# A change to a kernel

A Trainium2 kernel in raw Bass. Each change is traced through the code before it is run; then its result is given, and at the end why.

## The inputs

From the reference program:

~~~python
D_MODEL = 1024
BATCH = 1
SEQ = 512
DEPTH = 1
CTX_LEN = 256
GRID_W = 64
ATTN_HEADS = 8
ATTN_KV_HEADS = 2
ATTN_GROUP = ATTN_HEADS // ATTN_KV_HEADS
HEAD_DIM = 128
ROPE_AXIS_DIM = HEAD_DIM // 2
ROPE_THETA = 10000.0
Q_BLOCK = 128
GDN_HEADS = 8
GDN_DK = 128
GDN_DV = 128
GDN_CHUNK = 64
SHORT_CONV = 3
D_FF = 2816
FFN_CONV = 3
NORM_EPS = 1e-6
ATTN_Q_W = ATTN_HEADS * HEAD_DIM
ATTN_KV_W = ATTN_KV_HEADS * HEAD_DIM
GDN_QK_W = GDN_HEADS * GDN_DK
GDN_V_W = GDN_HEADS * GDN_DV
GDN_CONV_W = 2 * GDN_QK_W + GDN_V_W
IN_SPLITS = (ATTN_KV_W, ATTN_KV_W, GDN_CONV_W, 2 * GDN_HEADS, 2 * GDN_HEADS, ATTN_Q_W, GDN_V_W, 2 * D_MODEL)
CTX_COLS = 2 * ATTN_KV_W + GDN_CONV_W + 4 * GDN_HEADS
IN_COLS = CTX_COLS + ATTN_Q_W + GDN_V_W + 2 * D_MODEL
DEPTH_2 = 2
CHUNK = 64
D_MIX = D_MODEL
POOL_WIDTH = D_MIX // 4
DIFF_WIDTH = D_MIX // 2
GLA_WIDTH = D_MIX // 4
POOL_WINDOWS = (2, 4, 8, 16)
POOL_GROUPS = len(POOL_WINDOWS)
POOL_GDIM = POOL_WIDTH // POOL_GROUPS
EPS = 1e-6
def setup_inputs(seed=0):
    out = dict(first_inputs(seed))
    for name, value in second_inputs(seed + 1).items():
        if name != "x":
            out[name + "_2"] = value
    return out
def setup_inputs(seed=0):
    import zlib
    import numpy as np
    out = dict(_drawn_inputs(seed))
    spreads = {}
    factors = {'q_norm_w': 8.0,
     'k_norm_w': 8.0,
     'gdn_norm_w': 5.855,
     'ffn_conv_b': 4.752,
     'diff_lq2_2': 5.708,
     'gla_b_gate_2': 3.51,
     'gla_norm_g_2': 3.23}
    for name, (base, spread) in spreads.items():
        noise = np.random.default_rng([zlib.crc32(name.encode()), seed]).standard_normal(out[name].shape)
        drawn = base * np.exp(spread * noise) if base else spread * noise
        out[name] = jnp.asarray(drawn.astype(out[name].dtype))
    for name, factor in factors.items():
        out[name] = (out[name] * factor).astype(out[name].dtype)
    return out
~~~

## The kernel

This version passes the check below. Parts that the changes do not touch are left out, as marked.

~~~python
from contextlib import ExitStack, nullcontext
import concourse.bass as bass
import numpy as np
from concourse import mybir
F32 = mybir.dt.float32
F32R = mybir.dt.float32r
ALU = mybir.AluOpType
ACT = mybir.ActivationFunctionType
AX_X = mybir.AxisListType.X
P = 128
D = 1024
KD = D // P
LAT, CTX = 512, 256
TOK = LAT + CTX
TT, TL = TOK // P, LAT // P
EPS = 1e-6
HD = 128
HEADS, KV_HEADS = 8, 2
GROUP = HEADS // KV_HEADS
# ... lines 20 to 39 left out
    at = 0
# ... lines 41 to 50 left out
    at = 0
# ... lines 52 to 113 left out
    def at(self, n):
        return self.sem, self.base + n
def build(nc, t_vecs, t_mats, t_tabs, t_rope, t_x, t_w, out):
    with ExitStack() as top:
        signals = {}
        def sig(name):
            if name not in signals:
                signals[name] = Signal(top.enter_context(nc.semaphore(name)))
            return signals[name]
        joint = []
        def stage_block():
            return nullcontext(joint[-1]) if joint else nc.Block()
# ... lines 126 to 129 left out
        def sb(ctx, name, *shape):
            taken[name] = taken.get(name, 0) + 1
            name = name if taken[name] == 1 else f"{name}_{taken[name]}"
            return ctx.enter_context(nc.sbuf_tensor(name, [P, *shape], F32))
        def sbr(ctx, name, *shape):
            taken[name] = taken.get(name, 0) + 1
            name = name if taken[name] == 1 else f"{name}_{taken[name]}"
            return ctx.enter_context(nc.sbuf_tensor(name, [P, *shape], F32R))
        def far_pair(ctx, name, *shape):
            taken[name] = taken.get(name, 0) + 1
            return tuple(ctx.enter_context(nc.sbuf_tensor(f"{name}_{part}{taken[name]}", [P, *shape], F32R, side="right"))
# ... lines 141 to 148 left out
        ps = top.enter_context(nc.psum_tensor("ps", [P, 8, 512], F32))
# ... lines 150 to 155 left out
        def add(name, split=True):
# ... lines 157 to 176 left out
        loaded = [top.enter_context(nc.semaphore(f"unit_loaded{s}")) for s in range(RING)]
        unit_used, hi_ok, lo_ok = sig("unit_used"), sig("w_hi_made"), sig("w_lo_made")
        at = {"issued": 0, "used": 0, "hi": 0, "lo": 0}
        def stream_weights(sp, n_stage, ahead=RING, beyond=0):
            at["stage_end"] = unit_used.base + max(n_stage, 1) - (0 if ahead else 1) + beyond
            last = min(at["used"] + n_stage + ahead, len(units))
            for n in range(at["issued"], last):
# ... lines 184 to 186 left out
                elif m >= 0:
                    sp.wait_ge(lo_ok.sem, n_split[m] + 1)
# ... lines 189 to 203 left out
        def split_lo(dve, j):
            for n, slot, width in ready_to_split("lo", j):
# ... lines 206 to 208 left out
                nc.vector.tensor_tensor(w_lo[:, slot, 0:width], ring[:, n % RING, 0:width],
                                        as_f32(w_hi[:, slot, 0:width]), ALU.subtract).then_inc(*lo_ok.one())
        def unit(pe):
# ... lines 212 to 216 left out
            pe.wait_ge(lo_ok.sem, n_split[n] + 1)
# ... lines 218 to 440 left out
        def stage_attn_inputs(h, xn, q, kk, vtok, spare):
            evac = sig("gemm_evac")
            h_hi, h_whole, h_low = sig("norm_hi"), sig("norm_scaled"), sig("norm_low")
            parts = ((0, LAT), (LAT, TOK))
            rope_in, sq_ok, ss_ok, root_ok = sig("rope_in"), sig("qk_sq"), sig("qk_ss"), sig("qk_root")
            rs_ok, n_ok, rot_ok = sig("qk_rstd"), sig("qk_normed"), sig("qk_rot")
            cos_ok, sin_ok, done = sig("qk_cos"), sig("qk_sin"), sig("qk_done")
            items = [(kk[:, i, :], TOK, "k_norm") for i in range(KV_HEADS)] + \
                    [(q[:, i, :], LAT, "q_norm") for i in range(HEADS)]
            n_items = len(items)
            with ExitStack() as s:
# ... lines 452 to 456 left out
                with stage_block() as block:
# ... lines 458 to 528 left out
                    def _(dve):
                        def h_low_part(k):
                            dve.wait_ge(*h_whole.at(2 * k + 2))
# ... lines 532 to 535 left out
                        for k in range(KD):
                            if k > 1:
                                dve.wait_ge(*h_low.at(k - 1))
                            for p, (a, b) in enumerate(parts):
                                nc.vector.tensor_scalar(whole[:, k % 2, a:b], xn[:, k, a:b], mod[:, KD + k, p:p + 1],
                                                        mod[:, k, p:p + 1], ALU.mult, ALU.add).then_inc(*h_whole.one())
# ... lines 542 to 575 left out
                            nc.gpsimd.tensor_tensor(x, x, t1[:, i % 2, :], ALU.add).then_inc(*done.one())
            stage_end()
        def stage_attention(q, kk, vtok, pt, spill):
            s_ok, max_ok, nmax_ok, exp_ok, rinv_ok = (sig("score_done"), sig("max_done"), sig("nmax_done"),
                                                      sig("exp_done"), sig("rinv_done"))
            p_ok, t_ok, tev, pv_ok, o_ok = (sig("prob_done"), sig("probT_done"), sig("probT_evac"),
                                            sig("pv_done"), sig("pv_evac"))
            spilled = [sig("attn_spilled0"), sig("attn_spilled1")]
            n_items = HEADS * TL
            scale = HD ** -0.5
            with ExitStack() as s:
                pr = sb(s, "probs", 2, TOK)
                o = sb(s, "attn_out", 2, LAT)
                mx = sb(s, "row_max", n_items)
                nmx = sb(s, "neg_max", n_items)
                rsum = sb(s, "row_sum", n_items)
                rinv = sb(s, "row_inv", n_items)
                pt_bank = ps[:, 4:6, :].rearrange("p b n -> p (b n)")
                with stage_block() as block:
                    @block.sync
                    def _(sp):
                        stream_weights(sp, 0)
# ... lines 598 to 605 stand in the diff
                            h, t = divmod(i, TL)
                            if i > 1:
                                pe.wait_ge(*exp_ok.at(i - 1))
                            for a, b in ((0, LAT), (LAT, TOK)):
                                mm = nc.tensor.matmul(pair(i % 2)[:, a:b], q[:, h, t * P:(t + 1) * P],
                                                      kk[:, h // GROUP, a:b], start=True, stop=True)
                            mm.then_inc(*s_ok.one())
                        scores(0)
                        scores(1)
                        for i in range(n_items):
                            h, t = divmod(i, TL)
                            if i + 2 < n_items:
                                scores(i + 2)
                            pe.wait_ge(*p_ok.at(i + 1))
                            if i > 0:
                                pe.wait_ge(*tev.at(i))
                            for k in range(TT):
                                mm = nc.tensor.transpose(pt_bank[:, k * P:(k + 1) * P],
                                                         pr[:, i % 2, k * P:(k + 1) * P], ident)
                            mm.then_inc(*t_ok.one())
                            if t == TL - 1:
                                pe.wait_ge(*tev.at(i + 1))
# ... lines 628 to 654 left out
                    def _(act):
# ... lines 656 to 663 left out
                        for i in range(n_items):
# ... lines 665 to 672 left out
                            if t == TL - 1:
                                act.wait_ge(*pv_ok.at(h + 1))
                                if h >= 2:
                                    act.wait_ge(*spilled[h % 2].at(16 * (h // 2)))
# ... lines 677 to 679 left out
        def stage_gdn_inputs(h, q, kk, v, beta, log_a, spare, spill):
            sq_ok, ss_ok, root_ok, rs_ok, scaled = (sig("qk_sq"), sig("qk_ss"), sig("qk_root"),
                                                    sig("qk_rstd"), sig("qk_normed"))
            sq, root = (spare[:].rearrange("p t n -> p (t n)")[:, a * 2 * TOK:(a + 1) * 2 * TOK]
                        .rearrange("p (b n) -> p b n", b=2) for a in range(2))
            evac, taps, conv_ok, silu_ok = (sig("gemm_evac"), sig("conv_tap"), sig("conv_done"),
                                            sig("silu_done"))
            pad_ok, ga_ok, gd_ok = sig("pad_zero"), sig("gate_act"), sig("gate_dve")
            spilled, whole_ok = [sig("h_spilled0"), sig("h_spilled1")], sig("h_whole")
            dst = [q[:, i, :] for i in range(GH)] + [kk[:, i, :] for i in range(GH)] + \
                  [v[:, i, :] for i in range(GH)]
            n_items = len(dst)
            n_unit = 2 * GH
            def width(i):
                return LAT if i < GH else TOK
            wide = TOK + 4
            c0 = LAT + 3
            with ExitStack() as s:
                cb = sb(s, "conv_in", 2, wide)
                cv = sb(s, "conv_out", 2, wide)
                gt = sb(s, "gate_tmp", 6, 96)
                hw = sb(s, "h_whole_buf", 2, LAT)
                gate_rows = sb(s, "gate_rows", TOK)
                gate_evac, gate_t = sig("gate_evac"), sig("gate_turned")
                with stage_block() as block:
                    @block.sync
                    def _(sp):
                        stream_weights(sp, n_items + 1, ahead=0)
                        for k in range(KD):
                            sp.wait_ge(*whole_ok.at(k + 1))
                            sp.dma_start(spill[k], hw[:, k % 2, :]).then_inc(*spilled[k % 2].dma())
                        for c in range(2):
# ... lines 712 to 717 stand in the diff
                                pool.wait_ge(*spilled[k % 2].at(16 * (k // 2)))
                            nc.gpsimd.tensor_tensor(hw[:, k % 2, :], as_f32(h[0][:, k, 0:LAT]),
                                                    as_f32(h[1][:, k, 0:LAT]), ALU.add).then_inc(*whole_ok.one())
# ... lines 721 to 726 stand in the diff
                        mm.then_inc(*unit_used.one())
                        for n in range(n_items):
                            w = unit(pe)
                            if n > 2:
                                pe.wait_ge(*evac.at(n - 2))
                            product(pe, w, h, pair(n % 3), width(n)).then_inc(*unit_used.one())
                            if n == 0:
                                pe.wait_ge(*gate_evac.at(1))
                                for t in range(TT):
                                    mm = nc.tensor.transpose(ps[:, 7, t * 32:(t + 1) * 32],
                                                             gate_rows[0:32, t * P:(t + 1) * P], ident[0:32, 0:32])
                                mm.then_inc(*gate_t.one())
                            i = n - 2
                            if 0 <= i < n_unit:
# ... lines 741 to 746 stand in the diff
                                    if a < b:
                                        mm = nc.tensor.matmul(pair(3)[:, a:b], ones, sq[:, i % 2, a:b],
                                                              start=True, stop=True)
                                mm.then_inc(*ss_ok.one())
                    @block.scalar
                    def _(act):
                        split_hi(act, 2)
                        act.wait_ge(*unit_used.at(1))
                        nc.scalar.copy(gate_rows[0:32, :], pair(2)[0:32, 0:TOK]).then_inc(*gate_evac.one())
                        act.wait_ge(*gate_t.at(1))
                        raw = ps[:, 7, 0:192].rearrange("p (t s c) -> p s t c", s=2, c=16)
                        gv = [gt[:, i, :].rearrange("p (t c) -> p t c", c=16) for i in range(6)]
                        nc.scalar.activation(beta[:].rearrange("p d t h -> p t d h"),
                                             raw[:, 0].rearrange("p t (d h) -> p t d h", d=2),
                                             ACT.Sigmoid).then_inc(*ga_ok.one())
                        act.wait_ge(*gd_ok.at(2))
                        nc.scalar.activation(gt[:, 2, :], gt[:, 1, :], ACT.Exp, scale=-1.0).then_inc(*ga_ok.one())
                        nc.scalar.activation(gt[:, 5, 0:16], vec("a_log", 0, 16), ACT.Exp).then_inc(*ga_ok.one())
                        act.wait_ge(*ga_ok.at(3))
                        nc.scalar.activation(gt[:, 3, :], gt[:, 2, :], ACT.Ln, bias=1.0).then_inc(*ga_ok.one())
                        act.wait_ge(*pad_ok.at(1))
                        def silu(n):
# ... lines 769 to 849 left out
        def stage_gdn(q, kk, v, beta, log_a, o_tok):
# ... lines 851 to 862 left out
            dY1, dU1, dT1, dY, dU, dT = (S1("dve_y1"), S1("dve_u1"), S1("dve_t1"), S1("dve_y"), S1("dve_u"),
# ... lines 864 to 874 left out
            G, STEPS, CS = 4, TT, CTX // P
# ... lines 876 to 878 left out
            def ahead(n):
                return 0 < n <= CS
            def n_of(t, g):
                return G * t + g + 1
            def d_of(n, d):
                return 2 * n + d + 1
# ... lines 885 to 888 left out
            def pieces():
                for s in range((STEPS + 1) * PIECES + LAG):
                    for d in range(2):
                        n, k = divmod(s - LAG * d, PIECES)
                        if 0 <= n <= STEPS:
# ... lines 894 to 898 left out
            with ExitStack() as s:
                buf = {n: sb(s, "gdn_" + n, G, QUAD * P) for n in ("E", "U", "kd", "bv", "X", "St", "Pt", "O")}
# ... lines 901 to 932 left out
                def rest_groups(j):
                    return (N_REST - 2, N_REST - 1) if j == N_REST else (j - 2,)
                def rest_bank(j):
                    return own(rest_g(j))
                def col(a, t, g):
                    d, h0, tile = g // 2, QUAD * (g % 2), order[g // 2][t]
                    return a[:, d, tile, h0:h0 + QUAD].unsqueeze(2).to_broadcast([P, QUAD, P])
                def one_col(a, t, g, h):
                    d = g // 2
                    i = QUAD * (g % 2) + h
                    return a[:, d, order[d][t], i:i + 1]
                def facs(i):
                    return fac[:, i, :].rearrange("p (d t h) -> p d t h", d=2, h=GH)
                def rows(m):
                    return m.unsqueeze(1).to_broadcast([P, QUAD, P])
                def chunk(x, t, g, h):
                    c = order[g // 2][t] * P
                    return x[:, QUAD * (g % 2) + h, c:c + P]
                def block_rows(i):
                    return slice(B32 * i, B32 * (i + 1))
                def half_rows(a):
                    return slice(a, a + H64)
# ... lines 955 to 960 stand in the diff
                            sp.dma_start(o_tok[:, i % 4, :], rest[i]).then_inc(*rest_in[i % 4].dma())
                        sp.wait_ge(*pD.at(n_of(STEPS - 1, G - 1)))
                        sp.wait_ge(*pY5.at(d_of(STEPS - 1, 1)))
                        stream_weights(sp, 0)
                    @block.gpsimd
                    def _(pool):
                        def decay_operand(n, g):
                            nc.gpsimd.tensor_tensor(by_head(au(g)), rows(tab("gt" if g < 2 else "lt")),
                                                    col(log_a, n, g), ALU.mult).then_inc(*lAu.one())
                        def beta_decay(n, g):
                            pool.wait_ge(*aE.at(n_of(n, g)))
                            if n > 0:
                                pool.wait_ge(*pY5.at(d_of(n - 1, g // 2)))
                            nc.gpsimd.tensor_tensor(by_head(nn(g)), Bh("E", g), col(beta, n, g),
                                                    ALU.mult).then_inc(*lE.one())
                        def scale_state(t, g):
                            if t >= CS:
                                pool.wait_ge(*pO1.at(n_of(t - CS, g)))
                            else:
                                pool.wait_ge(*pKS.at(n_of(t, g)))
                            if t > 0:
                                pool.wait_ge(*dS.at(n_of(t - 1, g)))
                            nc.gpsimd.tensor_tensor(Bh("St", g), Bh("St", g), col(facs(2), t, g),
                                                    ALU.mult).then_inc(*lSt.one())
                        def add_out(t, g):
                            tile, h0 = order[g // 2][t], QUAD * (g % 2)
                            dst = o_tok[:, tile, h0 * P:(h0 + QUAD) * P]
                            pool.wait_ge(*dO2.at(n_of(t - CS, g)))
# ... lines 989 to 1005 stand in the diff
                                pool.wait_ge(*zero_ok.at(3))
                                pool.wait_ge(*exp_ok.at(1))
                            elif k == 1 and n == 3 and d == 0:
                                pool.wait_ge(*rest_used.at(2 * N_REST))
                                nc.gpsimd.memset(o_tok[:], 0.0).then_inc(*zero_ok.one())
                                pool.wait_ge(*zero_ok.at(4))
                            elif k in (4, 5) and 0 <= t < STEPS - 1:
                                if k == 4 and n < STEPS:
                                    pool.wait_ge(*dU1.at(d_of(n, d)))
                                scale_state(t, (a, b)[k - 4])
                            elif k == 6 and n + 1 < STEPS:
                                for g in (a, b):
                                    pool.wait_ge(*pD.at(n_of(n, g)))
                                    decay_operand(n + 1, g)
                            elif k in (11, 12) and t >= CS:
                                add_out(t, (a, b)[k - 11])
                    @block.scalar
                    def _(act):
                        act.wait_ge(*sums_ok.at(1))
                        nc.scalar.activation(fac[:].rearrange("p a b -> p (a b)"), ps[:, 7, 0:6 * TT * GH],
                                             ACT.Exp).then_inc(*exp_ok.one())
                        act.wait_ge(*be_ok.at(1))
                        def decay_factor(n, g):
                            act.wait_ge(*pD.at(n_of(n, g)))
                            if n > CS:
                                act.wait_ge(*pPT.at(n_of(n - 1 - CS, g)))
                            elif n > 0:
                                act.wait_ge(*lE.at(n_of(n - 1, g)))
                            nc.scalar.activation(B("E", g), own(g) if ahead(n) else aux(g), ACT.Exp).then_inc(*aE.one())
                        def scaled_ks(t, g):
                            act.wait_ge(*pKS.at(n_of(t, g)))
                            for h in range(QUAD):
                                mm = nc.scalar.activation(Bh("X", g)[:, h, :], by_head(own(g))[:, h, :],
                                                          ACT.Copy, scale=one_col(be, t, g, h))
                            mm.then_inc(*aKS.one())
                        def k_decayed(n, g):
                            act.wait_ge(*pKT.at(n_of(n, g)))
                            if n > 0:
                                act.wait_ge(*pS.at(n_of(n - 1, g)))
                            for h in range(QUAD):
                                mm = nc.scalar.activation(Bh("kd", g)[:, h, :], by_head(own(g))[:, h, :],
                                                          ACT.Copy, scale=one_col(facs(1), n, g, h))
                            mm.then_inc(*aKD.one())
                        for n, k, d in pieces():
                            t, a, b = n - 1, 2 * d, 2 * d + 1
                            prepare = n < STEPS
                            if k == 0 and prepare:
                                if n > CS:
                                    decay_factor(n, a)
                                    decay_factor(n, b)
                                elif n == d == 0:
                                    for g in range(G):
                                        decay_factor(0, g)
                                if n > 0:
                                    act.wait_ge(*pU4.at(d_of(n - 1, d)))
                                    act.wait_ge(*aT4.at(d_of(n - 1, d)))
# ... lines 1062 to 1065 left out
                            elif k == 2:
                                if prepare:
                                    act.wait_ge(*dN.at(n_of(n, b)))
                                    if n > 0:
                                        act.wait_ge(*pY4.at(d_of(n - 1, d)))
# ... lines 1071 to 1081 left out
                            elif k == 12 and prepare:
                                if ahead(n + 1):
# ... lines 1084 to 1096 left out
                                if n > 0:
                                    act.wait_ge(*pU5.at(d_of(n - 1, d)))
# ... lines 1099 to 1103 left out
                            elif k == 14 and n < STEPS - 1:
# ... lines 1105 to 1108 left out
                    def _(dve):
# ... lines 1110 to 1159 left out
                        def diagonal_packed(n, d):
                            dve.wait_ge(*dN.at(n_of(n, 2 * d + 1)))
                            if n > 0:
                                dve.wait_ge(*pY4.at(d_of(n - 1, d)))
# ... lines 1164 to 1168 left out
                        def one_off(n, d):
                            m = tab("one_up" if d else "one_lo", 0, B32 // 2).unsqueeze(1)
                            left = joined(tp[:, d, :], 1 - d, 1)
                            dve.wait_ge(*aPk.at(d_of(n, d)))
                            dve.wait_ge(*dPk.at(d_of(n, d)))
# ... lines 1174 to 1177 left out
                            dve.wait_ge(*dY1.at(d_of(n, d)))
                            dve.wait_ge(*aI.at(d_of(n, d)))
                            nc.vector.tensor_tensor(left, left, packed(ysb[:, d, 0:GH * B32 // 2], 1),
                                                    ALU.add).then_inc(*dT1.one())
                            dve.wait_ge(*dT1.at(d_of(n, d)))
                            nc.vector.transpose(up[:, d, :], tp[:, d, :]).then_inc(*dU1.one())
# ... lines 1184 to 1206 left out
                        for n, k, d in pieces():
                            t, a, b = n - 1, 2 * d, 2 * d + 1
                            prepare = n < STEPS
# ... lines 1210 to 1229 left out
                            elif k in (4, 6, 8, 10):
# ... lines 1231 to 1234 left out
                                elif k == 8 and 0 <= t < STEPS - 1:
# ... lines 1236 to 1238 left out
                            elif k in (5, 7, 9, 11):
                                if prepare:
                                    level_u(n, (k - 5) // 2, d)
                                if k == 9 and 0 <= t < STEPS - 1:
# ... lines 1243 to 1245 left out
                            elif k == 12 and prepare:
                                if n >= CS:
                                    decayed_scores(n, a)
                                dve.wait_ge(*pY4.at(d_of(n, d)))
                                nc.vector.tensor_scalar(ysb[:, d, 0:GH * B32], y_bank(d)[:, 0:GH * B32], -1.0, None,
                                                        ALU.mult).then_inc(*dY4.one())
                            elif k == 13 and prepare:
# ... lines 1253 to 1258 left out
                                dve.wait_ge(*pU4.at(d_of(n, d)))
# ... lines 1260 to 1269 left out
                                v_scaled(n, a)
                                v_scaled(n, b)
                            elif k == 14 and prepare:
                                dst = half_rows(halves(d)[0])
                                dve.wait_ge(*pY5.at(d_of(n, d)))
                                nc.vector.tensor_scalar(ysb[dst, d, :], y_bank(d)[dst], -1.0, None,
                                                        ALU.mult).then_inc(*dY5.one())
                            elif k == 15 and prepare:
                                dst, src = halves(d)
                                dve.wait_ge(*pU5.at(d_of(n, d)))
                                nc.vector.tensor_copy(u_all[half_rows(dst), d, :, src:src + H64],
                                                      by_head(u_bank(d)[half_rows(dst)], GH)).then_inc(*dU5.one())
                            if (n, k, d) in rest_at:
                                j = rest_at.index((n, k, d))
                                rest_copy(j)
                                if j > 1:
                                    rest_bias(j)
                            elif (n, k, d) == REST_END:
                                rest_bias(N_REST)
                                dve.wait_ge(*mod_b.at(N_REST))
                                nc.vector.tensor_scalar(mod[:, 4 * KD:5 * KD, :], mod[:, 4 * KD:5 * KD, :], 1.0, None,
                                                        ALU.add).then_inc(*mod_b.one())
# ... lines 1292 to 1297 stand in the diff
                                c = (2 * i + d) * TT * GH
                                mm = nc.tensor.matmul(ps[:, 7, c:c + TT * GH], m, la[:, d, :],
                                                      start=True, stop=True)
                        mm.then_inc(*sums_ok.one())
                        def four(dst, lhs, rhs, done):
                            for h in range(QUAD):
                                mm = nc.tensor.matmul(dst[:, h * P:(h + 1) * P], lhs(h), rhs(h),
                                                      start=True, stop=True)
                            mm.then_inc(*done.one())
                        def four_t(dst, src, done):
                            for h in range(QUAD):
                                mm = nc.tensor.transpose(dst[:, h * P:(h + 1) * P], src(h), ident)
                            mm.then_inc(*done.one())
                        def part(name, g):
                            return lambda h: buf[name][:, g, h * P:(h + 1) * P]
                        def n_block(d, h, rows_, c):
                            return nn(2 * d + h // QUAD)[rows_, (h % QUAD) * P + c.start:(h % QUAD) * P + c.stop]
                        def y_level(n, lev, d):
                            if lev == 0:
                                pe.wait_ge(*dU1.at(d_of(n, d)))
                            else:
                                pe.wait_ge(*dU.at(l_of(n, lev - 1, d)))
# ... lines 1320 to 1327 left out
                        def u_level(n, lev, d):
                            pe.wait_ge(*dY.at(l_of(n, lev, d)))
                            if lev == 0:
                                pe.wait_ge(*dT1.at(d_of(n, d)))
# ... lines 1332 to 1349 left out
                        def u_32(n, d):
                            pe.wait_ge(*dY4.at(d_of(n, d)))
# ... lines 1352 to 1364 left out
                        def y_64(n, d):
                            pe.wait_ge(*aUd.at(d_of(n, d)))
                            pe.wait_ge(*dU4.at(d_of(n, d)))
# ... lines 1368 to 1374 left out
                        def u_64(n, d):
                            pe.wait_ge(*dY5.at(d_of(n, d)))
                            pe.wait_ge(*aT4.at(d_of(n, d)))
# ... lines 1378 to 1386 left out
                        def delta(t, g):
                            pe.wait_ge(*dR.at(n_of(t, g)))
                            pe.wait_ge(*dU5.at(d_of(t, g // 2)))
                            for j in range(REST_0, N_REST):
                                if (t, g) == (rest_at[j][0] - 1, rest_g(j)):
                                    pe.wait_ge(*rows_ok.at(j + 1))
                                    pe.wait_ge(*mod_b.at(j - 1))
                            if (t, g) == (REST_END[0] - 1, rest_g(N_REST)):
                                pe.wait_ge(*mod_b.at(N_REST))
                            if t >= CS:
                                pe.wait_ge(*dO1.at(n_of(t - CS, g)))
                            four(own(g), part("U", g), part("bv", g), pDL)
                        def state(t, g):
                            pe.wait_ge(*aDL.at(n_of(t, g)))
                            four(own(g), part("kd", g), part("X", g), pS)
                        def scores_v(t, g):
                            pe.wait_ge(*aDL.at(n_of(t, g)))
                            if t < STEPS - 1:
                                pe.wait_ge(*dS.at(n_of(t, g)))
                            four(own(g), part("Pt", g), part("X", g), pO2)
                        def query_key(n, g):
                            if n > CS:
                                pe.wait_ge(*dO2.at(n_of(n - 1 - CS, g)))
                            else:
# ... lines 1411 to 1416 stand in the diff
                                pe.wait_ge(*lAu.at(n_of(n, g) - 2))
                            if n > CS:
                                pe.wait_ge(*dU5.at(d_of(n - 1, g // 2)))
                            elif n > 1:
                                pe.wait_ge(*dS.at(n_of(n - 2, g)))
                            elif n == 1 and g > 1:
                                pe.wait_ge(*rows_ok.at(REST_0))
                                pe.wait_ge(*mod_b.at(REST_0 - 2))
                            nc.tensor.matmul(own(g) if ahead(n) else aux(g), tab("le" if g < 2 else "ge"), au(g),
                                             start=True, stop=True).then_inc(*pD.one())
                        def gram(n, g):
                            if ahead(n):
                                pe.wait_ge(*dU5.at(d_of(n - 1, g // 2)))
                            else:
                                pe.wait_ge(*aE.at(n_of(n, g)))
                            four(aux(g), lambda h: chunk(kk, n, g, h), lambda h: chunk(kk, n, g, h), pKK)
                        def key_state(t, g):
                            if t == 0:
                                pe.wait_ge(*zero_ok.at(3))
                            else:
                                pe.wait_ge(*dS.at(n_of(t - 1, g)))
                            if t >= CS:
# ... lines 1439 to 1478 left out
                        def scores_turned(n, g):
                            pe.wait_ge(*(aKD if n < STEPS - 1 else dBV).at(n_of(n, g)))
                            pe.wait_ge(*dP.at(n_of(n - CS, g)))
                            four_t(own(g), part("E", g), pPT)
                        for n, k, d in pieces():
                            t, a, b = n - 1, 2 * d, 2 * d + 1
                            prepare = n < STEPS
# ... lines 1486 to 1489 left out
                            if k == 0:
# ... lines 1491 to 1493 left out
                                elif n == d == 0:
                                    for g in range(G):
# ... lines 1496 to 1506 left out
                            elif k in (4, 6, 8, 10):
# ... lines 1508 to 1513 left out
                                elif k == 8 and 0 <= t < STEPS - 1:
# ... lines 1515 to 1517 left out
                            elif k in (5, 7, 9, 11):
# ... lines 1519 to 1522 left out
                                elif k == 7 and 0 <= t < STEPS - 1:
# ... lines 1524 to 1526 left out
                                elif k == 11 and CS <= n < STEPS:
                                    query_key(n, a)
                            elif k == 12 and prepare:
                                if ahead(n + 1):
                                    decay(n + 1, a)
                                    decay(n + 1, b)
                                y_32(n, d)
                                if n >= CS:
                                    query_key(n, b)
                            elif k == 13 and prepare:
                                u_32(n, d)
                                v_turned(n, a)
                                v_turned(n, b)
                            elif k == 14 and prepare:
                                y_64(n, d)
                                if n < STEPS - 1:
                                    k_turned(n, a)
                                    k_turned(n, b)
                            elif k == 15 and prepare:
                                u_64(n, d)
                                if n >= CS:
                                    scores_turned(n, a)
            stage_end()
        def stage_gdn_out(h, o_tok, gdn, attn, y, mats, spill_h, spill_attn):
            z_ok, sq_ok, ss_ok, root_ok = sig("z_silu"), sig("o_sq"), sig("o_ss"), sig("o_root")
            rs_ok, on_ok, tr_ok, done = sig("o_rstd"), sig("o_normed"), sig("o_tr"), sig("gdn_done")
            high, low, mats_in = sig("gdn_hi"), sig("gdn_lo"), sig("mats_landed")
            h_hi, h_lo, a_hi, a_lo = sig("h_hi"), sig("h_lo"), sig("attn_hi"), sig("attn_lo")
# ... lines 1555 to 1560 stand in the diff
                zs = sb(s, "z_buf", LATER + 1, LAT)
                go = sb(s, "gdn_f32", 2, LAT)
                with stage_block() as block:
                    @block.sync
                    def _(sp):
                        sp.wait_ge(*v_read.at(0))
                        for k in range(KD):
# ... lines 1568 to 1573 stand in the diff
                        sp.wait_ge(*mats_in.at(16))
                    @block.tensor
                    def _(pe):
                        for n in range(GH + LATER):
                            if n < GH:
                                w = unit(pe)
                                if n > 1:
                                    pe.wait_ge(*z_ok.at(n - 1))
                                for a in range(KD if n == 0 else 1):
                                    if n == 0:
                                        pe.wait_ge(*h_lo.at(a + 1))
                                        mm = product(pe, tuple(p[:, a * P:(a + 1) * P] for p in w), h, ps[:, 0, :],
                                                     LAT, k0=a, nk=1, start=a == 0, stop=a == KD - 1)
                                    else:
                                        mm = product(pe, w, h, ps[:, n % 2, :], LAT)
                                mm.then_inc(*unit_used.one())
                            if n >= LATER:
                                m = n - LATER
                                pe.wait_ge(*on_ok.at(m // 2 + 1))
                                if m > 1:
                                    pe.wait_ge(*done.at(m - 1))
                                for t in range(TL):
# ... lines 1596 to 1738 left out
        def stage_project(src, x, nk, gain_of=None, load=None, sums=True, split=None, first_gain=None, arrival=None,
                          scaled_to=None):
            sq_ok, sum_ok, add_ok = sig("norm_sq"), sig("norm_sum"), sig("o_ss")
            done, high, low = sig("gemm_evac"), sig("src_hi"), sig("src_lo")
# ... lines 1743 to 1882 left out
        def stage_up(h, mid, norm, gain2):
            evac, taps, conv_ok, silu_ok, done = (sig("gemm_evac"), sig("conv_tap"), sig("conv_done"),
# ... lines 1885 to 1976 left out
        def stage_mixer(layer, u, x, first_gain, rstd, mats, mix):
# ... lines 1978 to 1987 left out
            evac, tok_evac = sig("gemm_evac"), sig("qk_done")
# ... lines 1989 to 1994 left out
            w_ok, prob_ok, t_ok, tev = sig("weight_done"), sig("prob_done"), sig("probT_done"), sig("probT_evac")
            pv_ok, o_ok, sq_ok = sig("pv_done"), sig("pv_evac"), sig("qk_sq")
            lam_ok, lame_ok, lams_ok = sig("lam_dve"), sig("lam_exp"), sig("lam_sum")
            hroot_ok, hrs_ok, hn_ok = sig("qk_root"), sig("qk_rstd"), sig("qk_normed")
# ... lines 1999 to 2559 left out
        def stage_mlp1(z, mid, n_tiles, rstd, fresh):
            evac, high, squared, low = sig("gemm_evac"), sig("mid_hi"), sig("qk_sq"), sig("mid_lo")
# ... lines 2562 to 2656 left out
                            nc.gpsimd.tensor_tensor(y[:, k, :], y[:, k, :], row[:],
                                                    ALU.mult).then_inc(*done_pool.one())
            stage_end()
        def lat_mod(j):
            return lambda k, part: mod[:, j * KD + k, part:part + 1]
        def spill(name):
            return nc.dram_tensor(name, (KD, P, LAT), F32, kind="Internal").ap()
        def split_pair(ctx, name, *shape):
            return sbr(ctx, name + "_hi", *shape), sbr(ctx, name + "_lo", *shape)
        spill_h, spill_attn = spill("spill_h"), spill("spill_attn")
        with ExitStack() as s:
            o_tok = sb(s, "o_tok", TL, GH * P)
            with ExitStack() as s2:
                gv_ = sb(s2, "gdn_v", GH, TOK)
                gk_ = sb(s2, "gdn_k", GH, TOK)
                gq_ = sb(s2, "gdn_q", GH, LAT)
                beta = sb(s2, "gdn_beta", 2, TT, GH)
                log_a = sb(s2, "gdn_log_a", 2, TT, GH)
                cs = sb(s2, "silu_c_buf", KD, 32)
                with ExitStack() as s3:
                    h = split_pair(s3, "h", KD, TOK)
                    stage_modulation(gk_, gv_, gq_)
# ... lines 2679 to 2687 stand in the diff
                y = sb(s2, "y", KD, LAT)
                gate = sb(s2, "merge_gates", 2, LAT)
                with ExitStack() as s3:
                    attn = split_pair(s3, "attn_back", KD, LAT)
                    h = split_pair(s3, "h_lat", KD, LAT)
                    gdn = split_pair(s3, "gdn_o", GH, LAT)
                    stage_gdn_out(h, o_tok, gdn, attn, y, mats, spill_h, spill_attn)
                    stage_merge(h, attn, gdn, y, gate)
                x = o_tok[:].rearrange("p t n -> p (t n)").rearrange("p (k n) -> p k n", k=KD)
                stage_project(y, x, KD, gain_of=lambda n: mod[:, 2 * KD + n, 0:1], load=t_x,
                              arrival=last_merge(y, gate))
            normed = ExitStack()
            u = far_pair(normed, "u", KD, LAT)
            rstd = sb(s, "rstd", LAT)
            gain2 = sb(s, "final_norm1", KD)
            with ExitStack() as s2:
                mid = split_pair(s2, "mid", KF, LAT)
                stage_up(u, mid, (x, u, LAT, lat_mod(4), lat_mod(3)), gain2)
                stage_project(mid, x, KF, gain_of=lambda n: mod[:, 5 * KD + n, 0:1],
                              split=(u, lambda n: gain2[:, n:n + 1]), first_gain=lambda n: vec("final", n))
            for layer in range(DEPTH2):
                with ExitStack() as s2:
# ... lines 2710 to 2728 left out
def _units(w, cols=P, kt=8):
    k, n = w.shape
    out = []
    for j in range(n // cols):
        for a in range(0, k // P, kt):
            b = min(kt, k // P - a)
            t = w[a * P:(a + b) * P, j * cols:(j + 1) * cols].reshape(b, P, cols).transpose(1, 0, 2)
            out.append(t.reshape(P, b * cols))
# ... lines 2737 to 2739 left out
def kernel(**inputs):
# ... lines 2741 to 2746 left out
    def put(name, a, at=0):
# ... lines 2748 to 2812 left out
    for name, us in weights.items():
# ... lines 2814 to 2817 left out
        else:
# ... lines 2819 to 2821 left out
            for u in us:
                c = u.shape[1]
                t_w[name].append(t[c][at[c]])
# ... lines 2825 to 2831 left out
~~~

## The check

Each version is built for the chip and then run in the instruction-level simulator with its race detector on. The run must end, and the outputs must be finite and agree with the reference within bounds. A version can fail by a data race, a semaphore race, a deadlock, NaN or inf, wrong values, a read of memory that it has not written, or a refusal by the build. The simulator fills memory that was never written with NaN and refuses most reads of bytes that still belong to an earlier tile.

## Change 1, to the kernel above

~~~diff
--- before.py
+++ after.py
@@ -598,8 +598,6 @@
                         for h in range(HEADS):
                             sp.wait_ge(*o_ok.at(h + 1))
                             sp.dma_start(spill[h], o[:, h % 2, :]).then_inc(*spilled[h % 2].dma())
-                        for c in range(2):
-                            sp.wait_ge(*spilled[c].at(8 * HEADS))
                     @block.tensor
                     def _(pe):
                         def scores(i):
@@ -712,6 +710,9 @@
                             sp.wait_ge(*spilled[c].at(8 * KD))
                     @block.gpsimd
                     def _(pool):
+                        pool.wait_ge(*sig("pv_evac").at(0))
+                        for c in range(2):
+                            pool.wait_ge(*sig(f"attn_spilled{c}").at(0))
                         nc.gpsimd.memset(cb[:], 0.0).then_inc(*pad_ok.one())
                         for k in range(KD):
                             if k >= 2:
@@ -721,6 +722,7 @@
                     @block.tensor
                     def _(pe):
                         w = unit(pe)
+                        pe.wait_ge(*sig("probT_evac").at(0))
                         for k in range(KD):
                             mm = product(pe, tuple(p[:, k * 32:k * 32 + P] for p in w), h, pair(2), TOK, k0=k, nk=1,
                                          start=k == 0, stop=k == KD - 1)
@@ -741,6 +743,7 @@
                                 pe.wait_ge(*sq_ok.at(i + 1))
                                 if i == 0:
                                     pe.wait_ge(*gd_ok.at(1))
+                                    pe.wait_ge(*sig("pv_evac").at(0))
                                 else:
                                     pe.wait_ge(*root_ok.at(i))
                                 for a, b in ((0, LAT), (LAT, width(i))):
@@ -955,6 +958,7 @@
                 with stage_block() as block:
                     @block.sync
                     def _(sp):
+                        sp.wait_ge(*sig("qk_normed").at(0))
                         for i in range(2 * N_REST):
                             if i >= 4:
                                 sp.wait_ge(*rest_used.at(i - 3))
@@ -989,17 +993,22 @@
                             if t > CS or g:
                                 pool.wait_ge(*lO.at(n_of(t - CS, g) - 1))
                             nc.gpsimd.tensor_tensor(dst, dst, B("O", g), ALU.add).then_inc(*lO.one())
+                        pool.wait_ge(*lo_ok.at(0))
                         for g in (2, 3):
                             decay_operand(0, g)
                         for n, k, d in pieces():
                             t, a, b = n - 1, 2 * d, 2 * d + 1
-                            if k == 0 and n < STEPS and not ahead(n):
+                            if k == 0 and n < STEPS and n > CS:
                                 beta_decay(n, a)
                                 beta_decay(n, b)
+                            elif k == n == d == 0:
+                                for g in range(G):
+                                    beta_decay(0, g)
                             elif k == 15 and ahead(n + 1):
                                 beta_decay(n + 1, a)
                                 beta_decay(n + 1, b)
                             elif k == 1 and n == d == 0:
+                                pool.wait_ge(*dU1.at(d_of(0, 0)))
                                 nc.gpsimd.memset(t64[:], 0.0).then_inc(*zero_ok.one())
                                 nc.gpsimd.memset(buf["U"][:], 0.0).then_inc(*zero_ok.one())
                                 nc.gpsimd.memset(buf["St"][:], 0.0).then_inc(*zero_ok.one())
@@ -1292,6 +1301,7 @@
                         split_lo(dve, 0)
                     @block.tensor
                     def _(pe):
+                        pe.wait_ge(*sig("qk_root").at(0))
                         for d in range(2):
                             for i, m in enumerate((tab("le" if d == 0 else "ge"), tab("gt" if d == 0 else "lt"),
                                                    ones)):
@@ -1411,6 +1421,8 @@
                                 pe.wait_ge(*dS.at(n_of(n - 1, g)))
                             four(own(g), lambda h: chunk(q, n, g, h), lambda h: chunk(kk, n, g, h), pQK)
                         def decay(n, g):
+                            if n == 0:
+                                pe.wait_ge(*sig("gemm_evac").at(-2 if g < 2 else -1))
                             if n == 0 and g < 2:
                                 pe.wait_ge(*dAu.at(g + 1))
                             else:
@@ -1555,6 +1567,7 @@
             ov = o_tok[:].rearrange("p t (h e) -> p (t h) e", e=P)
             v_read, last_delta, last_o = sig("gdn_pe_vtok"), sig("gdn_pe_delta"), sig("gdn_pool_o")
             LATER = 3
+            attn_spilled = sig("attn_spilled0"), sig("attn_spilled1")
             with ExitStack() as s:
                 sq = sb(s, "o_sq_buf", TL * GH // 2, P)
                 ss = sb(s, "o_ss_buf", TL * GH)
@@ -1568,6 +1581,7 @@
                             sp.dma_start(y[:, k, :], spill_h[k]).then_inc(*norm_in[k].dma())
                         for k in range(KD):
                             sp.wait_ge(*h_lo.at(k + 1))
+                            sp.wait_ge(*attn_spilled[k % 2].at(0))
                             sp.dma_start(y[:, k, :], spill_attn[k]).then_inc(*norm_in[k].dma())
                         stream_weights(sp, GH)
                         sp.dma_start(mats[:], t_mats).then_inc(*mats_in.dma())
@@ -2679,9 +2693,9 @@
                     vtok = gv_[:, 0:2, :].rearrange("p a n -> p (a n)").rearrange("p (t c) -> p t c", t=TT)
                     stage_attn_inputs(h, gk_, gq_, gk_, vtok, o_tok)
                     probs_t = o_tok[:].rearrange("p t n -> p (t n)")[:, 0:TT * LAT].rearrange("p (t n) -> p t n", t=TT)
+                    joint.append(s.enter_context(nc.Block()))
                     stage_attention(gq_, gk_, vtok, probs_t, spill_attn)
                     stage_gdn_inputs(h, gq_, gk_, gv_, beta, log_a, o_tok, spill_h)
-                joint.append(s.enter_context(nc.Block()))
                 stage_gdn(gq_, gk_, gv_, beta, log_a, o_tok)
             mats = sb(s, "mats", 6 * P)
             with ExitStack() as s2:
~~~

### Trace

1. The hunks, in order.
 - Attention sync: the final waits on `attn_spilled0/1` at `8 * HEADS` go.
 - gdn_inputs gpsimd: waits on `pv_evac.at(0)` and both `attn_spilled` at 0 before the memset of `cb`.
 - gdn_inputs tensor: `probT_evac.at(0)` before the gate product in `pair(2)`; `pv_evac.at(0)` at `i == 0` before the sums in `pair(3)`.
 - stage_gdn sync: `qk_normed.at(0)` before the `rest` DMAs into `o_tok`.
 - stage_gdn gpsimd: `lo_ok.at(0)` first; all four `beta_decay(0, g)` at `k == n == d == 0`; `dU1.at(d_of(0, 0))` before the memsets of `t64`, `U`, `St`.
 - stage_gdn tensor: `qk_root.at(0)` before the sums in bank 7; `gemm_evac.at(-2)` or `at(-1)` in `decay(0, g)`.
 - stage_gdn_out: `attn_spilled[k % 2].at(0)` before reading `spill_attn`.
 - Caller: the joint `nc.Block()` opens before attention, so two block boundaries vanish: attention to gdn_inputs, and gdn_inputs to gdn.

2. Meaning of `at(0)`. `at(n)` returns `self.base + n`. A base advanced at stage end makes `at(0)` the total of the earlier stages. The advance sits in left-out lines, but `stage_end()` closes the printed stages. For `attn_spilled0` the total is four DMAs of 16, that is 64, the same as the removed `at(8 * HEADS)`.

3. SBUF from attention to gdn_inputs. Bytes past `h`: `probs` 0–6144, `attn_out` 6144–10240, four 128-byte rows to 10752. New: `cb` 0–6176, `cv` 6176–12352, `gt` 12352–14656, `hw` 14656–18752, `gate_rows` 18752–21824. Only `cb` and `cv` land on old buffers. Is the memset of `cb` early? `pv_evac` at 8 follows the last PV, which needs every transpose of `probs`, and the spill waits cover the DMA reads of `attn_out`. `act.wait_ge(*pad_ok.at(1))` stands before `silu` is defined, and `cv` needs filled `cb` rows. Closed by the pool waits.

4. `q`, `kk`, `vtok`, `probs_t`. Their first new writers are silu outputs and the squares and roots in `spare` (3072 floats of `o_tok`, the extent of `probs_t`). Silu comes after `pad_ok`, hence after `pv_evac`. No write overtakes the attention reads.

5. PSUM at that boundary. Attention uses `pair(0)`, `pair(1)` for scores and banks 4, 5 for the transposes. The gate product goes to `pair(2)`, and `probT_evac.at(0)` says item 31 has left banks 4, 5. Item 31 also needed `p_ok` 32, so its scores in `pair(1)` and item 30's in `pair(0)` have been read. `n = 0`, `n = 1` are therefore safe; `n = 2` reuses `pair(2)` after `gate_evac.at(1)`, waited at `n == 0`.

6. Is bank 7 free for the gate transposes, which precede the new `pv_evac` wait? They wait on `gate_evac.at(1)`, incremented by a scalar copy queued behind attention's scalar work, where `act.wait_ge(*pv_ok.at(h + 1))` places the evacuation. The Trainium skill's PSUM page calls the ScalarE queue strict FIFO, and `four activations, one then_inc` in `scaled_ks` relies on that completion order too. Closed with moderate confidence; the store lines are left out.

7. DRAM `spill_attn`. The final SP waits are gone; readers are the loads in stage_gdn_out, now behind `attn_spilled[k % 2].at(0)`. Rows with k even came on semaphore 0, odd on 1, matching `h % 2`. The act wait `at(16 * (h // 2))` keeps one DMA in flight per semaphore, so a full count means landed data. That reader is covered.

8. gdn_inputs to gdn, `o_tok`. The `rest` DMAs overwrite `sq` and `root`. `qk_normed` is the last link: sq, sum, root, rstd, scaled. All 16 items done means both buffers have been read. SP closes it.

9. PSUM here. The sums go to bank 7, in `pair(3)`, read by the root activations; `qk_root.at(0)` covers them. Last products: item 21 in `pair(0)`, 22 in `pair(1)`, 23 in `pair(2)`. `at(-2)` means 22 evacuations, items 0–21; `at(-1)` adds 22. This fits `aux(0)`, `aux(1)` in banks 0, 1 and `aux(2)`, `aux(3)` in 2, 3; the definitions are left out. Later writes to banks 4, 5 follow scalar and vector results queued behind gdn_inputs' own evacuations.

10. Deadlock through `dU1`? Pool at s = 0 runs `decay_operand(0, 2)`, `(0, 3)`, then four `beta_decay`, then stops on `dU1` = 1. `beta_decay(0, g)` needs `aE` 1 to 4. Scalar computes all four at `n == d == 0`, tensor issues `decay(0, g)` for all G there, needing `lAu` 1 and 2 for g = 2, 3, already issued. `diagonal_packed(0, 0)` needs `dN` 2, fed by `lE`, already given for both lanes. The printed `zero_ok.at(3)` waits belong to t = 0, thus n = 1. `one_off` prints no `zero_ok` wait. With the old placement, lane 1's `beta_decay` would have sat behind the memset wait; hoisting puts it ahead of that wait. The lE order stays g = 0, 1, 2, 3, matching `n_of`. No cycle in the printed lines.

11. Memsets of `U` and `St`. Past the base of `h`, `E` to `St` fill 0–49152, exactly the two halves of `h`. Is `h` still being read? `dU1` follows tensor results issued after the last product, and matmuls complete in order. Pool's own reads of `h` come before `beta_decay` in its program, and `dU1` follows the `lE` counts of `beta_decay`. `E` is written after `pD`, again behind the products. Closed.

12. `Pt` 49152–57344 and `O` 57344–65536 cover `cb`, `cv`, `gt` and part of `hw` (63808–67904). `O` feeds `add_out`, t >= CS, late. The buffers after 65536 meet the tail of `hw` and `gate_rows` (67904–70976). Their order stands in left-out lines. `gate_rows` is read by the transposes at n = 0; `lo_ok.at(0)` on pool needs later weight slots released, so those reads are finished. For `hw`, spills k = 6, 7 are waited on by SP only, `spilled[c].at(8 * KD)`. Does a writer at 65536–67904 wait for SP? No printed line orders an early one, but which buffer lies there, and when it is first written, is unseen. This remains the open suspicion.

13. `v`, `kk`, `log_a`, `beta`. Tensor's `qk_root.at(0)` follows the last k item, after the gate work at the start of the scalar list. `v` readers come after vector and scalar work queued behind the last silu. The vector gate lines are left out.

14. Space and block. No buffer is added. The block entered on `s` outlives `s3`, and shared blocks already served stage_gdn and later stages.

15. Weighing. Each printed hazard of the two removed boundaries meets a wait with the right count, and the pool reordering matches the new `dU1` wait. The riskiest new access is the memset of `cb` over `probs` and `attn_out`, closed by `pool.wait_ge(*sig("pv_evac").at(0))` with the spill waits. The residual risk is a data race on the tail of `hw` against an unseen buffer. The forecast is a pass, with a race as the alternative.

Verdict before the run: it passes the check (chance of passing: 60 in 100).

### Result

The version failed with a data race.

~~~text
RaceCondition: Single-core race (core 0)
WRITE(gdn_E) without proper synchronization with prior op READ(h_hi) which is Pool instruction #28, but this WRITE is only synchronized with Pool instructions through #27.
Prior Instruction I-2212 :  PL TensorTensor out=[dt.float32@h_whole_buf_set:[[1024, 128], [1, 512]]] in=[dt.float32@h_hi_set:[[6144, 128], [1, 512]], dt.float32@h_lo_set:[[6144, 128], [1, 512]]] op=AluOpType.add  update:S[h_whole]++1
Current Instruction I-4302 : ACT Activation wait:S[gdn_pe_decay]>=1 out=[dt.float32@gdn_E_set:[[2048, 128], [1, 512]]] in=[dt.float32@ps_set:[[4096, 128], [1, 512]], 0, 1, 0] func=ActivationFunctionType.Exp  update:S[gdn_act_decay]++1
~~~

## Trying a fix

Pool instruction #28 adds `h[0]` and `h[1]` into `hw`; the scalar `Exp` of `decay_factor` writes `gdn_E` over the front of `h_hi`. Scalar knows Pool only through #27, likely the memset signalled by `pad_ok`. `E` group 0 is 512 floats at the base of `h`, the columns read for k = 0. `decay(0, 0)` waits on `dAu` and `gemm_evac`, neither of which counts the `whole_ok` additions; pe order covers only the product's reads. Moving `joint.append` ahead of attention removed the barrier that did. A repair must give scalar all eight `h_whole` counts before its first write. The same lost barrier covered the last DMA reads of `hw`, waited on only by SP; the head of the scalar list also precedes every `aE`, so both belong there.

~~~diff
--- before.py
+++ after.py
@@ -1031,4 +1031,7 @@
                     @block.scalar
                     def _(act):
+                        act.wait_ge(*sig("h_whole").at(0))
+                        for c in range(2):
+                            act.wait_ge(*sig(f"h_spilled{c}").at(0))
                         act.wait_ge(*sums_ok.at(1))
                         nc.scalar.activation(fac[:].rearrange("p a b -> p (a b)"), ps[:, 7, 0:6 * TT * GH],
~~~

After `stage_end()` the base of `h_whole` is 8 and that of each `h_spilled` is 64, so scalar starts after all reads of `h` by Pool and all DMA reads of `hw`. `beta_decay(0, g)` and what follows it inherit this through `aE`. No deadlock is expected: those additions and DMAs belong to gdn_inputs and need nothing from stage_gdn. The remaining risk is another overlap in unprinted buffers, in particular a write by vector or Pool that does not follow `aE`. Chance of passing: 72 in 100.

The patched version passed the check.

The run confirms that the waits on `h_whole` and `h_spilled` together close the race (not run on a chip). They cure it, with more order than needed: "must give scalar all eight" is false, since `E` for g = 0, 1 overlaps only the adds of k = 0 and 1, and by the printed waits g = 2, 3 already follow the adds through `lAu`. The `Exp` into `fac` now waits too. By the printed lines `decay(0, g)` for g < 2 could carry the wait (not run). The `h_whole` and `h_spilled` waits were not tested apart, so the run does not show that the `h_spilled` waits are needed; that rests on left-out lines.

## Why change 1 failed

A write on one engine needs a chain of waits back to every earlier read of its bytes by another engine; the block boundary before stage_gdn had supplied it. The Trainium skill's "Trainium Architecture — The Big Picture" calls unsynchronised concurrent access a real hazard. On a chip the k = 0 add probably finishes early; by the printed waits only `E` for g = 0 and g = 1, over the adds of k = 0 and k = 1, lacks the order (not run).

The trace in hindsight. Step 11 went wrong: "`E` is written after `pD`, again behind the products. Closed." The same step had just named the Pool's reads, but the wait on `dU1`, which follows `lE`, covers those for the Pool's own memsets, not for a ScalarE write. Step 10 had listed `lAu` for g = 2, 3 and no Pool signal for g < 2. Step 15 repeats the error when it says that each printed hazard meets a wait. Step 10 has a harmless slip as well: not every printed `zero_ok.at(3)` wait belongs to t = 0, since the Pool's own stands at n = 0, right after its memsets.

Step 12 asked the right kind of question about `hw`, but of a different buffer pair; the message did not confirm that suspicion. The patched version adds full `h_spilled` waits on Activation, which order its later writes; the unseen buffer's writer remains unknown. Step 6 also quotes `four activations, one then_inc`, which is no line of the code. The byte ranges in steps 3, 11 and 12 recount correctly.

To carry over. When a block boundary is removed and buffers are reused, list every engine and DMA that reads or writes the old bytes, and for each first writer of the new bytes find what orders it after each of them: a wait, direct or through other engines, or program order where that is enough. A wait on the matmuls does not by itself cover a Pool read of the same operand: it does so only where a matmul waited for follows that read through a wait, as `lAu` gives for g = 2, 3.
